# Ordering of the value matmuls and their PSUM read-out in the prompt MLA attention stage

A Trainium2 kernel in raw Bass, reviewed for correctness before it was run.

## The reference

~~~python
import jax, jax.numpy as jnp
from jax import lax
import numpy as np
D_MODEL = 1024
BATCH = 1
SEQ = 1024
DEPTH = 2
DEC_BATCH = 8
DEC_SEQ = 8
PAST_LEN = 8192
PAGE_SIZE = 128
GLA_HEADS = 4
GLA_DK = 32
GLA_DV = 64
GLA_WIDTH = GLA_HEADS * GLA_DV
GLA_LOWRANK = 16
GLA_GATE_TAU = 16.0
GLA_CHUNK = 32
LRU_WIDTH = 256
LRU_BLOCKS = 4
LRU_BLOCK_W = LRU_WIDTH // LRU_BLOCKS
CONV_WIDTH = 4
LRU_C = 8.0
MLA_HEADS = 8
MLA_NOPE = 64
MLA_ROPE = 32
MLA_V = 64
MLA_WIDTH = MLA_HEADS * MLA_V
MLA_Q_LORA = 256
MLA_KV_LORA = 128
ROPE_THETA = 10000.0
ATTN_Q_BLOCK = 128
MIX_WIDTH = GLA_WIDTH + LRU_WIDTH + MLA_WIDTH
D_FF = -(-8 * D_MODEL // (3 * 256)) * 256
DEEPNORM_ALPHA = (2.0 * DEPTH) ** 0.25
DEEPNORM_BETA = (8.0 * DEPTH) ** -0.25
IN_SIZES = (GLA_HEADS * GLA_DK, GLA_HEADS * GLA_DK, GLA_WIDTH, GLA_WIDTH, GLA_LOWRANK,
            LRU_WIDTH, LRU_WIDTH, MLA_Q_LORA, MLA_KV_LORA, MLA_ROPE)
IN_COLS = sum(IN_SIZES)
kernel_name = 'hybrid_gla_rglru_mla_deepnorm_adaln_step'
def _layer_norm(x, g, b, eps=1e-5):
    xf = x.astype(jnp.float32)
    mu = jnp.mean(xf, -1, keepdims=True)
    var = jnp.mean(jnp.square(xf - mu), -1, keepdims=True)
    return ((xf - mu) * lax.rsqrt(var + eps) * g + b).astype(x.dtype)
def _rms_norm(x, g, eps=1e-6):
    xf = x.astype(jnp.float32)
    return (xf * lax.rsqrt(jnp.mean(xf * xf, -1, keepdims=True) + eps) * g).astype(x.dtype)
def _rope(x, pos):
    half = MLA_ROPE // 2
    inv_freq = ROPE_THETA ** (-jnp.arange(half, dtype=jnp.float32) / half)
    ang = pos.astype(jnp.float32)[:, None] * inv_freq[None, :]
    ang = ang.reshape(ang.shape[0], *([1] * (x.ndim - 3)), half)
    cos, sin = jnp.cos(ang), jnp.sin(ang)
    xf = x.astype(jnp.float32)
    x1, x2 = xf[..., :half], xf[..., half:]
    return jnp.concatenate([x1 * cos - x2 * sin, x2 * cos + x1 * sin], -1).astype(x.dtype)
def _gla(q, k, v, logf, s0):
    B, T = q.shape[:2]
    C = GLA_CHUNK if T % GLA_CHUNK == 0 else T
    n = T // C
    def to_chunks(a):
        return a.astype(jnp.float32).reshape(B, n, C, *a.shape[2:]).transpose(1, 0, 3, 2, 4)
    causal = jnp.tril(jnp.ones((C, C), dtype=bool))[:, :, None]
    def step(s, inp):
        qb, kb, vb, gb = inp
        bcum = jnp.cumsum(gb, axis=2)
        diff = bcum[:, :, :, None, :] - bcum[:, :, None, :, :]
        decay = jnp.exp(jnp.where(causal, diff, -jnp.inf))
        attn = jnp.einsum('bhtk,bhsk,bhtsk->bhts', qb, kb, decay)
        o = jnp.einsum('bhts,bhsv->bhtv', attn, vb) + jnp.einsum('bhtk,bhkv->bhtv', qb * jnp.exp(bcum), s)
        b_last = bcum[:, :, -1:, :]
        s_new = jnp.exp(b_last[:, :, 0, :])[..., None] * s + jnp.einsum('bhsk,bhsv->bhkv', kb * jnp.exp(b_last - bcum), vb)
        return s_new, o
    s_fin, o = lax.scan(step, s0.astype(jnp.float32), (to_chunks(q), to_chunks(k), to_chunks(v), to_chunks(logf)))
    o = o.transpose(1, 0, 3, 2, 4).reshape(B, T, GLA_HEADS, GLA_DV)
    return o.astype(q.dtype), s_fin.astype(s0.dtype)
def _causal_conv(x, buf, w, b):
    T = x.shape[1]
    xp = jnp.concatenate([buf.astype(x.dtype), x], axis=1)
    y = b
    for kk in range(CONV_WIDTH):
        y = y + xp[:, kk:kk + T] * w[kk]
    return y, xp[:, T:]
def _block_diag(x, w):
    B, T, _ = x.shape
    return jnp.einsum('btnj,njk->btnk', x.reshape(B, T, LRU_BLOCKS, LRU_BLOCK_W), w).reshape(B, T, LRU_WIDTH)
def _rg_lru(x, h0, w_a, b_a, w_x, b_x, lam):
    xf = x.astype(jnp.float32)
    r = jax.nn.sigmoid((_block_diag(x, w_a) + b_a).astype(jnp.float32))
    i = jax.nn.sigmoid((_block_diag(x, w_x) + b_x).astype(jnp.float32))
    log_a = -LRU_C * r * jax.nn.softplus(-lam.astype(jnp.float32))
    a = jnp.exp(log_a)
    u = jnp.sqrt(-jnp.expm1(2.0 * log_a)) * (i * xf)
    u = u.at[:, 0].add(a[:, 0] * h0.astype(jnp.float32))
    def combine(lhs, rhs):
        a1, b1 = lhs
        a2, b2 = rhs
        return a1 * a2, a2 * b1 + b2
    _, h = lax.associative_scan(combine, (a, u), axis=1)
    return h.astype(x.dtype), h[:, -1].astype(h0.dtype)
def _mla_attend(q_lat, q_rope, ckv, kr, q_pos):
    B, T, H, L = q_lat.shape
    S = ckv.shape[1]
    qb = ATTN_Q_BLOCK if T % ATTN_Q_BLOCK == 0 else T
    nb = T // qb
    k_pos = jnp.arange(S, dtype=jnp.int32)
    scale = (MLA_NOPE + MLA_ROPE) ** -0.5
    def blocks(a):
        return a.reshape(B, nb, qb, *a.shape[2:]).swapaxes(0, 1)
    def one_block(args):
        ql, qr, qp = args
        s = (jnp.einsum('bqhl,bsl->bhqs', ql, ckv) + jnp.einsum('bqhr,bsr->bhqs', qr, kr)).astype(jnp.float32) * scale
        s = jnp.where((k_pos[None, :] <= qp[:, None])[None, None], s, -jnp.inf)
        p = jax.nn.softmax(s, axis=-1).astype(ckv.dtype)
        return jnp.einsum('bhqs,bsl->bqhl', p, ckv)
    o = lax.map(one_block, (blocks(q_lat), blocks(q_rope), q_pos.reshape(nb, qb)))
    return o.swapaxes(0, 1).reshape(B, T, H, L)
def _layer(x, ada, pos, s_gla, h_lru, conv_buf, past_ckv, past_kr, lw):
    (w_in, gla_w_gate, gla_b_gate, gla_norm_g, conv_w, conv_b, lru_w_a, lru_b_a, lru_w_x, lru_b_x, lru_lambda,
     mla_q_norm_g, mla_w_uq, mla_kv_norm_g, mla_w_uk, mla_w_uv, w_out, ln1_g, ln1_b,
     ffn_w_gu, ffn_w_down, ln2_g, ln2_b) = lw
    B, T, _ = x.shape
    shift1, scale1, gate1, shift2, scale2, gate2 = [a[:, None, :] for a in jnp.split(ada, 6, axis=-1)]
    h = x * (1 + scale1) + shift1
    split_at = [int(v) for v in np.cumsum(IN_SIZES)[:-1]]
    gq, gk, gv, gg, glr, lx, lgate, dq, dkv, kr_raw = jnp.split(h @ w_in, split_at, axis=-1)
    q = gq.reshape(B, T, GLA_HEADS, GLA_DK) * (GLA_DK ** -0.5)
    k = gk.reshape(B, T, GLA_HEADS, GLA_DK)
    v = gv.reshape(B, T, GLA_HEADS, GLA_DV)
    logf = jax.nn.log_sigmoid((glr @ gla_w_gate + gla_b_gate).astype(jnp.float32)) / GLA_GATE_TAU
    o, s_gla_new = _gla(q, k, v, logf.reshape(B, T, GLA_HEADS, GLA_DK), s_gla)
    o_gla = (_rms_norm(o, gla_norm_g) * jax.nn.silu(gg.reshape(B, T, GLA_HEADS, GLA_DV))).reshape(B, T, GLA_WIDTH)
    xc, conv_new = _causal_conv(lx, conv_buf, conv_w, conv_b)
    hseq, h_new = _rg_lru(xc, h_lru, lru_w_a, lru_b_a, lru_w_x, lru_b_x, lru_lambda)
    o_lru = jax.nn.gelu(lgate) * hseq
    q_all = jnp.einsum('btr,rhd->bthd', _rms_norm(dq, mla_q_norm_g), mla_w_uq)
    q_nope = q_all[..., :MLA_NOPE]
    q_rope = _rope(q_all[..., MLA_NOPE:], pos)
    ckv_new = _rms_norm(dkv, mla_kv_norm_g)
    kr_new = _rope(kr_raw, pos)
    if past_ckv is None:
        keys_c, keys_r = ckv_new, kr_new
    else:
        keys_c = jnp.concatenate([past_ckv.astype(x.dtype), ckv_new], axis=1)
        keys_r = jnp.concatenate([past_kr.astype(x.dtype), kr_new], axis=1)
    q_lat = jnp.einsum('bthn,lhn->bthl', q_nope, mla_w_uk)
    o_lat = _mla_attend(q_lat, q_rope, keys_c, keys_r, pos)
    o_mla = jnp.einsum('bthl,lhv->bthv', o_lat, mla_w_uv).reshape(B, T, MLA_WIDTH)
    mix = jnp.concatenate([o_gla, o_lru, o_mla], axis=-1) @ w_out
    x = _layer_norm(DEEPNORM_ALPHA * x + gate1 * mix, ln1_g, ln1_b)
    h2 = x * (1 + scale2) + shift2
    g_ff, u_ff = jnp.split(h2 @ ffn_w_gu, 2, axis=-1)
    f = (jax.nn.silu(g_ff) * u_ff) @ ffn_w_down
    x = _layer_norm(DEEPNORM_ALPHA * x + gate2 * f, ln2_g, ln2_b)
    return x, s_gla_new, h_new, conv_new, ckv_new, kr_new
def setup_inputs(seed: int = 0) -> dict:
    key = jax.random.key(seed)
    ks = iter(jax.random.split(key, 64))
    f32 = jnp.float32
    def nrm(shape, scale=1.0):
        return scale * jax.random.normal(next(ks), shape, f32)
    def gain(shape):
        return 1.0 + nrm(shape, 0.02)
    n_pages = PAST_LEN // PAGE_SIZE
    n_used = DEC_BATCH * n_pages
    n_phys = n_used + max(1, n_used // 4)
    inp = {}
    inp['x_prompt'] = nrm((BATCH, SEQ, D_MODEL))
    inp['x_sample'] = nrm((DEC_BATCH, DEC_SEQ, D_MODEL))
    inp['c_prompt'] = nrm((BATCH, D_MODEL))
    inp['c_sample'] = nrm((DEC_BATCH, D_MODEL))
    inp['state_gla'] = nrm((DEPTH, DEC_BATCH, GLA_HEADS, GLA_DK, GLA_DV), 0.5)
    inp['state_lru'] = nrm((DEPTH, DEC_BATCH, LRU_WIDTH), 0.5)
    inp['state_conv'] = nrm((DEPTH, DEC_BATCH, CONV_WIDTH - 1, LRU_WIDTH))
    inp['cache_ckv'] = nrm((DEPTH, n_phys, PAGE_SIZE, MLA_KV_LORA))
    inp['cache_krope'] = nrm((DEPTH, n_phys, PAGE_SIZE, MLA_ROPE))
    inp['page_table'] = jax.random.permutation(next(ks), n_phys)[:n_used].reshape(DEC_BATCH, n_pages).astype(jnp.int32)
    inp['ln_in_g'] = gain((D_MODEL,))
    inp['ln_in_b'] = nrm((D_MODEL,), 0.02)
    inp['w_ada'] = nrm((DEPTH, D_MODEL, 6 * D_MODEL), 0.5 * D_MODEL ** -0.5)
    inp['b_ada'] = nrm((DEPTH, 6 * D_MODEL), 0.02)
    inp['w_in'] = nrm((DEPTH, D_MODEL, IN_COLS), D_MODEL ** -0.5)
    inp['gla_w_gate'] = nrm((DEPTH, GLA_LOWRANK, GLA_HEADS * GLA_DK), GLA_LOWRANK ** -0.5)
    inp['gla_b_gate'] = nrm((DEPTH, GLA_HEADS * GLA_DK), 0.1)
    inp['gla_norm_g'] = gain((DEPTH, GLA_DV))
    inp['lru_conv_w'] = nrm((DEPTH, CONV_WIDTH, LRU_WIDTH), CONV_WIDTH ** -0.5)
    inp['lru_conv_b'] = nrm((DEPTH, LRU_WIDTH), 0.02)
    inp['lru_w_a'] = nrm((DEPTH, LRU_BLOCKS, LRU_BLOCK_W, LRU_BLOCK_W), LRU_BLOCK_W ** -0.5)
    inp['lru_b_a'] = nrm((DEPTH, LRU_WIDTH), 0.02)
    inp['lru_w_x'] = nrm((DEPTH, LRU_BLOCKS, LRU_BLOCK_W, LRU_BLOCK_W), LRU_BLOCK_W ** -0.5)
    inp['lru_b_x'] = nrm((DEPTH, LRU_WIDTH), 0.02)
    a_c = jax.random.uniform(next(ks), (DEPTH, LRU_WIDTH), f32, 0.9, 0.999)
    sig = a_c ** (1.0 / LRU_C)
    inp['lru_lambda'] = jnp.log(sig) - jnp.log1p(-sig)
    inp['mla_q_norm_g'] = gain((DEPTH, MLA_Q_LORA))
    inp['mla_w_uq'] = nrm((DEPTH, MLA_Q_LORA, MLA_HEADS, MLA_NOPE + MLA_ROPE), MLA_Q_LORA ** -0.5)
    inp['mla_kv_norm_g'] = gain((DEPTH, MLA_KV_LORA))
    inp['mla_w_uk'] = nrm((DEPTH, MLA_KV_LORA, MLA_HEADS, MLA_NOPE), MLA_KV_LORA ** -0.5)
    inp['mla_w_uv'] = nrm((DEPTH, MLA_KV_LORA, MLA_HEADS, MLA_V), MLA_KV_LORA ** -0.5)
    inp['w_out'] = nrm((DEPTH, MIX_WIDTH, D_MODEL), DEEPNORM_BETA * MIX_WIDTH ** -0.5)
    inp['ln1_g'] = gain((DEPTH, D_MODEL))
    inp['ln1_b'] = nrm((DEPTH, D_MODEL), 0.02)
    inp['ffn_w_gu'] = nrm((DEPTH, D_MODEL, 2 * D_FF), D_MODEL ** -0.5)
    inp['ffn_w_down'] = nrm((DEPTH, D_FF, D_MODEL), DEEPNORM_BETA * D_FF ** -0.5)
    inp['ln2_g'] = gain((DEPTH, D_MODEL))
    inp['ln2_b'] = nrm((DEPTH, D_MODEL), 0.02)
    return inp
def reference(x_prompt, x_sample, c_prompt, c_sample, state_gla, state_lru, state_conv, cache_ckv, cache_krope,
              page_table, ln_in_g, ln_in_b, w_ada, b_ada, w_in, gla_w_gate, gla_b_gate, gla_norm_g,
              lru_conv_w, lru_conv_b, lru_w_a, lru_b_a, lru_w_x, lru_b_x, lru_lambda,
              mla_q_norm_g, mla_w_uq, mla_kv_norm_g, mla_w_uk, mla_w_uv, w_out, ln1_g, ln1_b,
              ffn_w_gu, ffn_w_down, ln2_g, ln2_b):
    bp, tp, _ = x_prompt.shape
    bs, ts, _ = x_sample.shape
    n_pages = PAST_LEN // PAGE_SIZE
    dt = x_prompt.dtype
    pos_p = jnp.arange(tp, dtype=jnp.int32)
    pos_s = PAST_LEN + jnp.arange(ts, dtype=jnp.int32)
    zero_gla = jnp.zeros((bp, GLA_HEADS, GLA_DK, GLA_DV), dt)
    zero_h = jnp.zeros((bp, LRU_WIDTH), dt)
    zero_conv = jnp.zeros((bp, CONV_WIDTH - 1, LRU_WIDTH), dt)
    xp = _layer_norm(x_prompt, ln_in_g, ln_in_b)
    xs = _layer_norm(x_sample, ln_in_g, ln_in_b)
    cp = jax.nn.silu(c_prompt)
    cs = jax.nn.silu(c_sample)
    st_p, st_s = [], []
    for l in range(DEPTH):
        lw = (w_in[l], gla_w_gate[l], gla_b_gate[l], gla_norm_g[l], lru_conv_w[l], lru_conv_b[l],
              lru_w_a[l], lru_b_a[l], lru_w_x[l], lru_b_x[l], lru_lambda[l],
              mla_q_norm_g[l], mla_w_uq[l], mla_kv_norm_g[l], mla_w_uk[l], mla_w_uv[l], w_out[l],
              ln1_g[l], ln1_b[l], ffn_w_gu[l], ffn_w_down[l], ln2_g[l], ln2_b[l])
        ada_p = cp @ w_ada[l] + b_ada[l]
        ada_s = cs @ w_ada[l] + b_ada[l]
        xp, *sp = _layer(xp, ada_p, pos_p, zero_gla, zero_h, zero_conv, None, None, lw)
        past_ckv = cache_ckv[l][page_table].reshape(bs, n_pages * PAGE_SIZE, MLA_KV_LORA)
        past_kr = cache_krope[l][page_table].reshape(bs, n_pages * PAGE_SIZE, MLA_ROPE)
        xs, *ss = _layer(xs, ada_s, pos_s, state_gla[l], state_lru[l], state_conv[l], past_ckv, past_kr, lw)
        st_p.append(sp)
        st_s.append(ss)
    def stk(outs, j):
        return jnp.stack([o[j] for o in outs])
    return (xp, xs, stk(st_p, 0), stk(st_s, 0), stk(st_p, 1), stk(st_s, 1), stk(st_p, 2), stk(st_s, 2),
            stk(st_p, 3), stk(st_s, 3), stk(st_p, 4), stk(st_s, 4))
_drawn_inputs = setup_inputs
def setup_inputs(seed=0):
    import zlib
    import numpy as np
    out = dict(_drawn_inputs(seed))
    spreads = {}
    factors = {'cache_ckv': 8.0,
     'cache_krope': 8.0,
     'gla_norm_g': 8.0,
     'lru_b_a': 8.0,
     'lru_b_x': 7.569,
     'mla_q_norm_g': 8.0,
     'mla_w_uq': 4.73,
     'mla_kv_norm_g': 2.828,
     'mla_w_uk': 5.261}
    for name, (base, spread) in spreads.items():
        noise = np.random.default_rng([zlib.crc32(name.encode()), seed]).standard_normal(out[name].shape)
        drawn = base * np.exp(spread * noise) if base else spread * noise
        out[name] = __import__('jax').numpy.asarray(drawn.astype(out[name].dtype))
    for name, factor in factors.items():
        out[name] = (out[name] * factor).astype(out[name].dtype)
    return out
~~~

## The kernel before

This version failed with a data race:

~~~text
PsumBankConflict: PSUM bank conflict (core 0): PE WRITE(psum) and the earlier Activation READ(psum) both use PSUM bank 6, partitions 0-31, and nothing orders them: the earlier instruction is Activation instruction #265 and engine PE is only synchronized with Activation instructions through #262. Two engines may not access one 2048-byte PSUM bank within the same 32-partition quadrant at the same time, reads included and whether or not their bytes overlap (here partitions 0-127 on Activation and 0-63 on PE): the bank is one single-ported RAM per partition and the hardware does not arbitrate. On trn2 the NEFF runs to completion and NRT reports TRAINIUM_NC_ERROR_TYPE_PSUM_COLLISION (NRT_EXEC_COMPLETED_WITH_ERR, code 1004), a colliding read can return corrupted data and a colliding Activation or DVE write is mostly dropped; measured for every pairing of a PE write, an Activation read or write and a DVE read or write in one block, clean across quadrants and across banks. Order the two with a semaphore wait, or put them on different banks. (neuron-cc's scheduler fences such pairs, in a pass concourse does not run; Tile serializes the accesses to each PSUM bank.)
Prior Instruction I-5115 : ACT TensorCopy wait:S[o_in_psum]>=1 out=[dt.float32@hT_50_set+5248:[[8704, 128], [1, 128]]] in=[dt.float32@psum_set+3072:[[4096, 128], [1, 128]]]  update:S[o_read]++1
[cut]
~~~

Parts that the change does not touch are left out, as marked.

~~~python
from contextlib import ExitStack
import numpy as np
import concourse.bass as bass
from concourse import mybir
F32 = mybir.dt.float32
BF16 = mybir.dt.bfloat16
F32R = mybir.dt.float32r
I32 = mybir.dt.int32
ALU = mybir.AluOpType
ACT = mybir.ActivationFunctionType
AX = mybir.AxisListType
P = 128
D = 1024
KD = D // P
DEPTH = 2
assert DEPTH == 2
TP = 1024
SB, ST = 8, 8
TS = SB * ST
T = TP + TS
NBLK = 9
SMP = NBLK - 1
GROUPS = [(0, 384), (384, 384), (768, 320)]
PAST, PAGE = 8192, 128
H_GLA, DK, DV = 4, 32, 64
LOWRANK = 16
TAU = 16.0
GC = 32
LRU_C = 8.0
H, NOPE, ROPE, VD = 8, 64, 32, 64
HALF = ROPE // 2
QL, L = 256, 128
ROPE_THETA = 10000.0
DFF = 2816
NF = DFF // P
ALPHA = (2.0 * DEPTH) ** 0.25
SCALE = (NOPE + ROPE) ** -0.5
NEG = -1e30
NPG = PAST // PAGE
KT_N = PAST // P
NCH = 4
CT = 768
CA = 512
CB = LOWRANK + QL + L + ROPE
B_DQ, B_KV, B_KR = LOWRANK, LOWRANK + QL, LOWRANK + QL + L
Q_ADA, Q_LN1G, Q_LN1B, Q_LN2G, Q_LN2B = 0, 48, 56, 64, 72
Q_CW, Q_CB, Q_BA, Q_BX, Q_LAM, Q_N = 80, 88, 90, 92, 94, 96
M_SH1, M_SC1, M_G1, M_SH2, M_SC2, M_G2 = 0, 8, 16, 24, 32, 40
C_ID, C_GP, C_LP, C_MP, C_GS, C_LS, C_MS, C_BD = 0, 128, 388, 516, 644, 780, 844, 908
C_CM, C_ONE, C_SM, C_RT, C_RC, C_CS, C_RM, C_SEL, C_II, C_N = 1164, 1292, 1420, 1932, 2220, 3308, 3820, 3828, 3837, 3901
# ... lines 51 to 54 left out
def constants(n_phys):
# ... lines 56 to 75 left out
    pos = np.concatenate([np.arange(TP), PAST + np.tile(np.arange(ST), SB)]).astype(np.float32)
# ... lines 77 to 92 left out
def build(nc, a, out, n_phys):
    ctx = ExitStack()
    with ctx:
# ... lines 96 to 99 left out
        XT = at("xT", o_xt, [P, KD, T])
        HT = at("hT", o_ht, [P, KD, T])
        CST = at("consts", o_c, [P, C_N])
        o = o_c + up(C_N * 4)
        BC = at("causal_bf", o, [P, P], BF16)
        BI = at("ident_bf", o + 256, [P, P], BF16)
        o += 512
        CTT = at("cT", o, [P, KD, 9]); o += up(KD * 36)
        ADA = at("adaT", o, [P, 48, 9]); o += up(48 * 36)
        PRM = at("params", o, [P, Q_N]); o += up(Q_N * 4)
        EPS = at("eps", o, [P, 2]); o += up(32)
        IBASE = at("idx_base", o, [P, NCH + 1]); o += up(32)
        PT = at("page_of", o, [P, SB], I32); o += up(32)
        IDX = at("piece_row", o, [P, SB, NCH + 1], I32); o += up(SB * (NCH + 1) * 4)
        STT = at("stats", o, [P, 2, 2, 6]); o += up(96)
        MV = at("mean_var", o, [P, 2, 2]); o += up(32)
        SD = at("ln_std", o, [P, 2, 1]); o += up(32)
        RS = at("ln_rstd", o, [P, 2, 1]); o += up(32)
        TMPF = at("ffn_sample_tmp", o, [P, 2, TS]); o += up(2 * TS * 4)
        KRT = at("kr_sampleT", o, [ROPE, TS]); o += up(TS * 4)
# ... lines 120 to 123 left out
        GQT = at("gqT", o, [P, T]); o += up(T * 4)
        GKT = at("gkT", o, [P, T]); o += up(T * 4)
        LXP = at("lx_prompt", o, [P, 2, TP + 3]); o += up(2 * (TP + 3) * 4 + 8)
        LXS = at("lx_sample", o, [P, 2, SB, ST + 3]); o += up(2 * SB * (ST + 3) * 4)
        LG = at("lgateT", o, [P, 2, T]); o += up(2 * T * 4)
        TOKA = at("gv_gg", o, [P, NBLK, CA]); o += up(NBLK * CA * 4)
        o_tokb = o
        TOKB = at("glr_dq_dkv_kr", o, [P, NBLK, CB]); o += up(NBLK * CB * 4)
        r2 = -(-o // 64) * 64
        end = nc.sbuf_usable_end - base0
        Z = at("z", r1, [P, NBLK, D])
        assert r1 + NBLK * D * 4 <= end
        PSUM = ctx.enter_context(nc.psum_tensor("psum", [P, 8, 512], F32))
# ... lines 137 to 142 left out
        def sem(name):
            s = held[-1].enter_context(nc.semaphore(name))
            taken.append(s.num)
            return s
        def clear(numbers):
            numbers = sorted(numbers)
            while numbers:
                n = 1
                while n < len(numbers) and numbers[n] == numbers[0] + n:
                    n += 1
                nc.gpsimd.dma_reset(range(numbers[0], numbers[0] + n))
# ... lines 154 to 309 left out
        WADA = at("w_ada_first", o, [P, NA1, 4, KD, P]); o += NA1 * 4 * KD * P * 4
# ... lines 311 to 354 left out
        WAN = at("w_ada_pair", o_ht + 4 * T * 4, [P, 2, 2, KD, P])
        AEV = at("ada_rows", (end - 1024) // 32 * 32, [P, 256])
        ADA_PAIRS, ADA_BLK = 24, 3
# ... lines 358 to 382 left out
        HIN, HIL = at("h_in_hi", o_hi, [P, KD, T]), at("h_in_lo", o_ht, [P, KD, T])
        o_in = o_hi + KD * T * 4
        WAR, WAL = at("w_in_A", o_in, [P, KD, CA]), at("w_in_A_lo", o_in, [P, KD, CA])
        WAH = at("w_in_A_hi", r1, [P, KD, CA])
# ... lines 387 to 390 left out
        WBR, WBL = at("w_in_B", o_tokb - KD * CB * 4, [P, KD, CB]), at("w_in_B_lo", o_tokb - KD * CB * 4, [P, KD, CB])
        o_b1 = o_in + KD * CA * 4
        WBH1 = at("w_in_B_hi_1", o_b1, [P, KD - KB0, CB])
        assert o_b <= o_tokb - KD * CB * 4 and o_b1 + (KD - KB0) * CB * 4 <= end and o_b1 + KD * P * 4 <= end
        o_raw = (o_b1, o_in, o_in + KD * P * 4)
        o_thi = (o_small, o_in + 2 * KD * P * 4, o_in + 3 * KD * P * 4)
        WTR = [at(f"w_in_T_{i}", o, [P, KD, P]) for i, o in enumerate(o_raw)]
        WTL = [at(f"w_in_T_lo_{i}", o, [P, KD, P]) for i, o in enumerate(o_raw)]
        WTH = [at(f"w_in_T_hi_{i}", o, [P, KD, P]) for i, o in enumerate(o_thi)]
        def stage_in():
# ... lines 401 to 410 left out
            with nc.Block() as block:
# ... lines 412 to 429 left out
                def _(pe):
# ... lines 431 to 448 left out
                    for g in range(8, len(items)):
                        kind, i, n = items[g]
                        pe.wait_ge(s_ev[g % 2], (g - 8) // 2 + 1)
                        if kind == "T" and n == 0:
                            pe.wait_ge(s_tl, i + 1)
                        for k in range(KD):
                            if kind == "A" and i == 0:
                                pe.wait_ge(s_al, k + 1)
                            ins = part(g, k)
                        ins.then_inc(s_mm, 1)
                def read(eng, par, g):
                    def put(o, i, scale=None):
                        if scale is not None and par == 0:
                            return eng.mul(o, i, scale)
                        if scale is not None:
# ... lines 464 to 488 left out
                def _(act):
# ... lines 490 to 500 left out
                    for g in range(len(items)):
                        if g == GT0 - 6:
                            split(0)
                        elif g >= GT0 and (g - GT0) % 3 == 0 and (g - GT0) // 3 + 1 < NT:
                            split((g - GT0) // 3 + 1)
                        if g % 2 == 0:
                            read(act, 0, g)
                @block.vector
                def _(dve):
# ... lines 510 to 522 left out
                    for g in range(len(items)):
                        if g == GT0 - 6:
                            split(0)
                        elif g >= GT0 and (g - GT0) % 3 == 0 and (g - GT0) // 3 + 1 < NT:
                            split((g - GT0) // 3 + 1)
                        if g % 2 == 1:
# ... lines 529 to 534 left out
        XC = at("xc", o, [P, 2, T]); o += up(2 * T * 4)
        LR = at("lru_r", o, [P, 2, T]); o += up(2 * T * 4)
        LI = at("lru_i", o, [P, 2, T]); o += up(2 * T * 4)
        LA = at("lru_a", o, [P, 2, T]); o += up(2 * T * 4)
        LF = at("lru_f", o, [P, 2, T]); o += up(2 * T * 4)
        WLRU = at("w_lru", o, [P, 2, 2, P]); o += up(4 * P * 4)
        CVS = at("conv_state", o, [P, 2, SB, 3]); o += up(2 * SB * 3 * 4)
        CVO = at("conv_new", o, [P, 2, 9, 3]); o += up(2 * 27 * 4 + 8)
        H0 = at("lru_h0", o, [P, 2, SB]); o += up(2 * SB * 4)
        HN = at("lru_hn", o, [P, 2, 9]); o += up(72 + 24)
        SPL = at("softplus", o, [P, 2, 2]); o += up(32)
# ... lines 546 to 667 left out
        GB = at("log_forget", o, [P, NBLK, P]); o += up(NBLK * P * 4)
        GX = at("gla_tmp", o, [P, NBLK, H_GLA * DV]); o += up(NBLK * 256 * 4)
        OG = at("gla_o", o, [P, NBLK, H_GLA * DV]); o += up(NBLK * 256 * 4)
        EX = at("gla_exps", o, [P, 5, P]); o += up(5 * P * 4)
        EG = at("gla_chunk_decay", o, [P, 2, 8]); o += up(64)
        QB = at("gla_q_blocks", o, [P, H_GLA, P]); o += up(512 * 4)
        KP = at("gla_k_prime", o, [P, P]); o += up(512)
        Q2 = at("gla_q_inter", o, [P, P]); o += up(512)
        K2 = at("gla_k_inter", o, [P, P]); o += up(512)
        AM = at("gla_attn", o, [P, H_GLA, P]); o += up(2048)
        SR = at("gla_state_ring", o, [P, 5, 256]); o += up(5 * 1024)
        SS0 = at("gla_sample_states", o, [P, SB, 256]); o += up(SB * 1024)
        UM = at("gla_update", o, [P, 2, 256]); o += up(2048)
        Q2M = at("gla_q_by_seq", o, [P, SB, TS]); o += up(SB * TS * 4)
        K2M = at("gla_k_by_seq", o, [TS, SB, P]); o += up(SB * P * 4)
        GLT = at("glrT", o, [LOWRANK, 2, P]); o += up(1024)
        WG = at("gla_w_gate", o, [LOWRANK, P]); o += up(512)
        BG = at("gla_b_gate", o, [1, P]); o += up(512)
        GN = at("gla_norm_g", o, [P, DV]); o += up(256)
        GS = at("gla_rms", o, [P, NBLK * H_GLA]); o += up(NBLK * 16)
        assert o <= end, (o, end)
        def stage_gla():
# ... lines 690 to 702 left out
            UB = (4, 5, 2)
# ... lines 704 to 937 left out
        QLAT = at("q_latT", o, [P, SB, H, ST]); o += up(TS * H * 4)
        QRB = at("q_rope_blocks", o, [P, SB, 2, H, ST]); o += up(SB * 2 * 64 * 4)
        CKS = at("ckv_sample", o, [TS, P]); o += up(512)
        WUV = at("w_uv", o, [P, H * VD]); o += up(H * VD * 4)
        SNEW = at("scores_new", o, [H * ST, SB, TS]); o += up(SB * TS * 4)
        o_keep = o
        HP = H // 2
        V = at("v", o, [P, SMP, H * VD]); o += up(SMP * H * VD * 4)
        PTT = at("probsT", o, [P, 4, TP]); o += up(4 * TP * 4)
# ... lines 947 to 949 left out
        SQ = at("mla_sq", o, [P, NBLK, L])
        QNT = at("q_normT", o, [P, 2, T]); o += up(2 * T * 4)
        CKT = at("ckvT", o, [P, T]); o += up(T * 4)
        SQJ = at("mla_sq_q", o, [P, NBLK, QL])
        QT = at("qT", o, [P, 4, T]); o += up(4 * T * 4)
        KT = at("kT", o, [96, 4, TP]); o += up(4 * TP * 4)
        WUQ = at("w_uq", o, [P, 2, H, P]); o += up(2 * H * P * 4)
        WUK1 = at("w_uk_1", o, [P, 4 * NOPE]); o += up(4 * NOPE * 4)
        assert o <= end, (o, end)
        PR = at("probs", o_tokb, [P, 3, TP])
        assert 3 * TP * 4 <= r2 - o_tokb
        WUKT = at("w_ukT", o_ht + 7 * T * 4, [NOPE, H, P])
        assert H * P <= T
        o = o_small
        KRN = at("kr_turned", o, [P, NBLK, ROPE]); o += up(NBLK * ROPE * 4)
        RQ = at("mla_rms", o, [P, 2, NBLK]); o += up(2 * NBLK * 4 + 8)
        GQ = at("mla_q_norm", o, [P, QL]); o += up(QL * 4)
        GK = at("mla_kv_norm", o, [P, L]); o += up(L * 4)
        NM = at("mla_neg_max", o, [P, 2]); o += up(32)
        SUMS = at("mla_sums", o, [P, 4]); o += up(32)
        RTMP = at("rope_tmp", o, [P, 384]); o += up(384 * 4)
        assert o <= r1
        def stage_mla_prompt():
# ... lines 973 to 980 left out
            s_sc, s_mx, s_ex, s_rc, s_pn = (sem(x) for x in (
                "scores_in_psum", "max_ready", "probs_ready", "sum_inverted", "probs_scaled"))
            s_pt, s_pc, s_o, s_or = (sem(x) for x in ("probs_turned", "probsT_ready", "o_in_psum", "o_read"))
            s_sn, s_nc = sem("scores_new_psum"), sem("scores_new_kept")
            turns = [("w", 0, 0), ("w", 1, 0), ("k", 0, 0), ("k", 1, 0), ("k", 2, 0), ("c", 0, 0), ("c", 1, 0), ("c", 2, 0)]
# ... lines 986 to 990 left out
            QORD = (7, 0, 6, 1, 5, 2, 4, 3)
            items = [(hp, qb, f) for hp in range(HP) for qb in QORD for f in range(2)]
            NI, PER = len(items), 2 * SMP
            proj = [("k", 0, 0), ("k", 1, 0)] + [("q", n, f) for f in range(2) for n in range(3)] + [("l", 0, 0), ("l", 0, 1)]
            NPJ = len(proj)
# ... lines 996 to 1014 left out
            with nc.Block() as block:
# ... lines 1016 to 1059 left out
                def _(pe):
# ... lines 1061 to 1066 left out
                                ins = pe.transpose(bank(g % 8)[0:NOPE, h * P:h * P + P],
                                                   (WUK0, WUK1)[i][:, h * NOPE:h * NOPE + NOPE], ident)
                        elif kind == "k":
                            pe.wait_ge(s_kr, 1)
                            for x, b in enumerate(blocks(i)):
                                ins = pe.transpose(bank(g % 8)[0:ROPE, x * P:x * P + rows(b)], KRN[0:rows(b), b, :],
                                                   CST[0:rows(b), C_ID:C_ID + rows(b)])
                        else:
                            pe.wait_ge(s_kv if kind == "c" else s_dq, blocks(i)[-1] + 1)
                            lo = B_KV if kind == "c" else B_DQ + c * P
                            for x, b in enumerate(blocks(i)):
                                ins = pe.transpose(bank(g % 8)[:, x * P:x * P + rows(b)], TOKB[0:rows(b), b, lo:lo + P],
                                                   CST[0:rows(b), C_ID:C_ID + rows(b)])
                        ins.then_inc(s_t, 1)
                    pe.wait_ge(s_inv, 16)
                    for blk in range(SMP):
                        if blk == 0:
                            pe.wait_ge(*turn_read(6))
                            pe.wait_ge(*turn_read(7))
                        else:
                            pe.wait_ge((s_va, s_vd)[(blk - 1) % 2], (blk - 1) // 2 + 1)
                        pe.matmul(bank(6 + blk % 2), CKT[:, blk * P:blk * P + P], WUV, start=True,
                                  stop=True).then_inc(s_v, 1)
                    pe.wait_ge(s_va, SMP // 2)
                    pe.wait_ge(s_vd, SMP // 2)
                    pe.wait_ge(s_ta, len(t_act))
                    pe.wait_ge(s_td, len(t_dve))
                    pe.wait_ge(s_inq, 16)
                    def project(i):
                        hp, j = order[i]
                        kind, n, f = proj[j]
                        prev = before(i)
                        if prev is not None:
                            pe.wait_ge(s_pa, prev + 1)
                            if prev in on_dve:
                                pe.wait_ge(s_pd, on_dve.index(prev) + 1)
                        ps = bank(pbank(i))
                        if kind == "q":
                            t0, w = GROUPS[n]
                            for k in range(2):
                                ins = pe.matmul(ps[:, 0:w], WUQ[:, k, 2 * hp + f, :], QNT[:, k, t0:t0 + w],
                                                start=(k == 0), stop=(k == 1))
                        elif kind == "k":
                            ins = pe.matmul(ps, (WUK0, WUK1)[hp // 2][:, (hp % 2) * P:(hp % 2) * P + P],
                                            CKT[:, n * 512:n * 512 + 512], start=True, stop=True)
                        else:
                            pe.wait_ge(s_pa, hp * NPJ + proj.index(("q", 2, f)) + 1)
                            ins = pe.matmul(ps[:, 0:TS], WUKT[:, 2 * hp + f, :], QT[0:NOPE, 2 * (hp % 2) + f, TP:T],
                                            start=True, stop=True)
                        ins.then_inc(s_pj, 1)
                    def scores(i):
                        hp, qb, f = items[i]
                        s = 2 * (hp % 2) + f
                        if i >= 2:
                            pe.wait_ge(s_ex, i - 1)
                        if i % PER == 0:
                            if i == 0:
                                pe.wait_ge(s_kx, 1)
                            pe.wait_ge(s_pa, (hp + 1) * NPJ)
                            pe.wait_ge(s_pd, (hp + 1) * 8)
                            pe.wait_ge(s_rp, (hp + 1) * 6)
                        q = QT[0:96, s, qb * P:qb * P + P]
                        nk = (qb + 1) * P
                        for b in range(-(-nk // 512)):
                            w = min(512, nk - 512 * b)
                            last = 512 * b + w == nk
                            o_ = bank(2 * (i % 2) + b)
                            ins = pe.matmul(o_[:, 0:w], q, KT[:, s, 512 * b:512 * b + w], start=True, stop=not last)
                            if last:
                                ins = pe.matmul(o_[:, w - P:w], BI, BC, start=False, stop=True)
                        ins.then_inc(s_sc, 1)
                    def turn(i):
                        pe.wait_ge(s_pn, i + 1)
                        for t in t_of[i]:
                            _, j0, n = tb[t]
                            if t >= 2:
                                pe.wait_ge(s_pc, t - 1)
                            for j in range(n):
                                ins = pe.transpose(bank(4 + t % 2)[:, j * P:j * P + P],
                                                   PR[:, i % 3, (j0 + j) * P:(j0 + j) * P + P], ident)
                            ins.then_inc(s_pt, 1)
                    def values(m):
                        hp, qb, _ = items[2 * m]
                        pe.wait_ge(s_pc, t_of[2 * m + 1][-1] + 1)
                        if m >= 4:
                            pe.wait_ge(s_or, m - 3)
                        for j in range(qb + 1):
                            for f in range(2):
                                h = 2 * hp + f
                                ins = pe.matmul(bank(6)[64 * f:64 * f + 64, (m % 4) * P:(m % 4) * P + P],
                                                V[:, j, h * VD:h * VD + VD], PTT[:, (2 * m + f) % 4, j * P:j * P + P],
                                                start=(j == 0), stop=(j == qb), skip_group_check=True)
                        ins.then_inc(s_o, 1)
                    for i in range(NPJ):
                        project(i)
                    for i in range(NI + 4):
                        if i < NI:
                            scores(i)
                        if i >= 4 and i % 2 == 0:
                            values(i // 2 - 2)
                        for hp, j in pj_at.get(i, []):
                            project(hp * NPJ + j)
                        if 2 <= i < NI + 2:
                            turn(i - 2)
                    values(NI // 2 - 1)
                    pe.wait_ge(s_pa, len(order))
                    pe.wait_ge(s_z, 2 + H)
                    for b in range(SB):
                        pe.matmul(bank(7)[0:64, b * TS:b * TS + TS], QLAT[:, b].rearrange("p h t -> p (h t)"),
                                  CKT[:, TP:T], start=True, stop=False)
                        pe.matmul(bank(7)[0:64, b * TS:b * TS + TS], QRB[0:ROPE, b, 0].rearrange("p h t -> p (h t)"),
                                  KRT, start=False, stop=True).then_inc(s_sn, 1)
                def turned(eng, copy, g):
                    kind, i, c = turns[g]
                    eng.wait_ge(s_t, g + 1)
                    ps = bank(g % 8)
                    t0 = 4 * i * P
                    w = min(512, T - t0)
                    if kind == "w":
                        ins = copy(WUKT[:, 4 * i:4 * i + 4, :].rearrange("p h k -> p (h k)"), ps[0:NOPE, :])
                    elif kind == "k" and i == 2:
                        ins = copy(KRT, ps[0:ROPE, 0:w])
                    elif kind == "k":
                        ins = copy(KT[64:96, 0, t0:t0 + w], ps[0:ROPE, 0:w])
                    elif kind == "c":
                        ins = copy(CKT[:, t0:t0 + w], ps[:, 0:w])
                    else:
                        ins = copy(QNT[:, c, t0:t0 + w], ps[:, 0:w])
                    return ins
                def scores_item(i):
                    return (items[i][1] + 1) * P
                @block.scalar
                def _(act):
                    act.wait_ge(s_z, 1)
                    for blk in range(NBLK):
                        ins = act.activation(SQJ[:, blk, :], TOKB[:, blk, B_DQ:B_DQ + QL], ACT.Square, accum_out=RQ[:, 0, blk:blk + 1])
                        if blk == 4:
                            act.wait_ge(s_sq, 1)
                            act.activation(RQ[:, 1], RQ[:, 1], ACT.Sqrt, scale=1.0 / L, bias=EPS[:, 1:2]).then_inc(s_rt, 1)
                    ins.then_inc(s_sq, 1)
                    act.wait_ge(s_sq, 2)
                    act.activation(RQ[:, 0], RQ[:, 0], ACT.Sqrt, scale=1.0 / QL, bias=EPS[:, 1:2]).then_inc(s_rt, 1)
                    for g in t_act:
                        turned(act, act.copy, g).then_inc(s_ta, 1)
                    for blk in range(0, SMP, 2):
                        act.wait_ge(s_v, blk + 1)
                        act.copy(V[:, blk, :], bank(6)).then_inc(s_va, 1)
                    def read(i):
                        hp, j = order[i]
                        kind, n, f = proj[j]
                        act.wait_ge(s_pj, i + 1)
                        ps = bank(pbank(i))
                        if hp >= 2 and j == 0:
                            act.wait_ge(s_sc, (hp - 1) * PER)
                        if kind == "q":
                            t0, w = GROUPS[n]
                            ins = act.copy(QT[0:NOPE, 2 * (hp % 2) + f, t0:t0 + w], ps[0:NOPE, 0:w])
                        elif kind == "k":
                            ins = act.copy(KT[0:NOPE, 2 * (hp % 2), n * 512:n * 512 + 512], ps[0:NOPE, :])
                        else:
                            ins = act.copy(QLAT[:, :, 2 * hp + f, :], ps[:, 0:TS].rearrange("p (b t) -> p b t", b=SB))
                        ins.then_inc(s_pa, 1)
                    def keep(m):
                        hp, qb, _ = items[2 * m]
                        act.wait_ge(s_o, m + 1)
                        act.copy(HT[:, 4 + hp, qb * P:qb * P + P],
                                 bank(6)[:, (m % 4) * P:(m % 4) * P + P]).then_inc(s_or, 1)
                    def scale(i):
                        act.wait_ge(s_rc, i + 1)
                        v = PR[:, i % 3, 0:scores_item(i)]
                        act.mul(v, v, SUMS[:, i % 4:i % 4 + 1]).then_inc(s_pn, 1)
                    for i in range(NPJ):
                        read(i)
                    act.wait_ge(s_out, 64)
                    for i in range(NI):
                        nk = scores_item(i)
                        act.wait_ge(s_mx, i + 1)
                        if i >= 3:
                            act.wait_ge(s_pt, t_of[i - 3][-1] + 1)
                        act.activation(PR[:, i % 3, 0:nk], bank(2 * (i % 2), 2)[:, 0:nk], ACT.Exp,
                                       bias=NM[:, i % 2:i % 2 + 1], accum_out=SUMS[:, i % 4:i % 4 + 1]).then_inc(s_ex, 1)
                        if i:
                            scale(i - 1)
                        if i >= 5 and i % 2:
                            keep((i - 5) // 2)
                        for hp, j in pj_at.get(i, []):
                            read(hp * NPJ + j)
                    scale(NI - 1)
                    for m in range((NI - 5) // 2, NI // 2):
                        keep(m)
                @block.vector
                def _(dve):
                    lk = chain(dve, "mla_dve")
                    dve.wait_ge(s_z, 1)
                    kv = TOKB[:, :, B_KV:B_KV + L]
                    lk(dve.tensor_tensor(SQ, kv, kv, ALU.mult))
                    dve.tensor_reduce(RQ[:, 1], SQ, AX.X, ALU.add).then_inc(s_sq, 1)
                    cos = CST[:, C_RT:C_RT + NBLK * 32].rearrange("p (b x) -> p b x", b=NBLK)[:, :, 0:HALF]
                    sin = CST[:, C_RT:C_RT + NBLK * 32].rearrange("p (b x) -> p b x", b=NBLK)[:, :, HALF:32]
                    x1, x2 = TOKB[:, :, B_KR:B_KR + HALF], TOKB[:, :, B_KR + HALF:B_KR + ROPE]
                    k1, k2 = KRN[:, :, 0:HALF], KRN[:, :, HALF:ROPE]
                    s1 = RTMP[:, 0:NBLK * HALF].rearrange("p (b x) -> p b x", b=NBLK)
                    s2 = RTMP[:, NBLK * HALF:2 * NBLK * HALF].rearrange("p (b x) -> p b x", b=NBLK)
                    dve.tensor_tensor(k1, x1, cos, ALU.mult)
                    dve.tensor_tensor(s1, x2, sin, ALU.mult)
                    dve.tensor_tensor(k2, x2, cos, ALU.mult)
                    lk(dve.tensor_tensor(s2, x1, sin, ALU.mult))
                    dve.tensor_tensor(k1, k1, s1, ALU.subtract)
                    dve.tensor_tensor(k2, k2, s2, ALU.add).then_inc(s_kr, 1)
                    dve.wait_ge(s_ing, 32)
                    dve.tensor_scalar(GQ, GQ, SCALE, None, ALU.mult).then_inc(s_gs, 1)
                    dve.wait_ge(s_rt, 1)
                    lk(dve.reciprocal(RQ[:, 1], RQ[:, 1]))
                    for blk in range(NBLK):
                        dve.scalar_tensor_tensor(kv[:, blk, :], kv[:, blk, :], RQ[:, 1, blk:blk + 1], GK,
                                                 ALU.mult, ALU.mult).then_inc(s_kv, 1)
                    dve.wait_ge(s_rt, 2)
                    lk(dve.reciprocal(RQ[:, 0], RQ[:, 0]))
                    dve.wait_ge(s_gs, 1)
                    for blk in range(NBLK):
                        dq = TOKB[:, blk, B_DQ:B_DQ + QL]
                        dve.scalar_tensor_tensor(dq, dq, RQ[:, 0, blk:blk + 1], GQ, ALU.mult, ALU.mult).then_inc(s_dq, 1)
                    dve.wait_ge(s_kv, NBLK)
                    dve.tensor_copy(CKS, kv[0:TS, SMP, :])
                    for g in t_dve:
                        turned(dve, dve.tensor_copy, g).then_inc(s_td, 1)
                    for blk in range(1, SMP, 2):
                        dve.wait_ge(s_v, blk + 1)
                        dve.tensor_copy(V[:, blk, :], bank(7)).then_inc(s_vd, 1)
                    def read(i):
                        hp, j = order[i]
                        kind, n, f = proj[j]
                        if kind == "l":
                            return
                        dve.wait_ge(s_pj, i + 1)
                        ps = bank(pbank(i))
                        if hp >= 2 and j == 0:
                            dve.wait_ge(s_sc, (hp - 1) * PER)
                        if kind == "k":
                            dve.tensor_copy(KT[0:NOPE, 2 * (hp % 2) + 1, n * 512:n * 512 + 512],
                                            ps[NOPE:P, :]).then_inc(s_pd, 1)
                            return
                        t0, w = GROUPS[n]
                        s, x = 2 * (hp % 2) + f, on_pool.index(i)
                        if x:
                            dve.wait_ge(s_rp, x)
                        if hp >= 2 and n == 0:
                            dve.wait_ge(s_z, 2 + 2 * (hp - 1) + f)
                        dve.tensor_tensor(QT[64:96, s, t0:t0 + w], ps[64:96, 0:w],
                                          CST[64:96, C_RC + t0:C_RC + t0 + w], ALU.mult)
                        dve.tensor_tensor(RTMP[64:96, 0:w], ps[96:128, 0:w],
                                          CST[96:128, C_RC + t0:C_RC + t0 + w], ALU.mult).then_inc(s_pd, 1)
                    def maximum(i):
                        dve.wait_ge(s_sc, i + 1)
                        if i >= 2:
                            dve.wait_ge(s_ex, i - 1)
                        dve.tensor_reduce(NM[:, i % 2:i % 2 + 1], bank(2 * (i % 2), 2)[:, 0:scores_item(i)], AX.X,
                                          ALU.max, negate=True).then_inc(s_mx, 1)
                    def invert(i):
                        dve.wait_ge(s_ex, i + 1)
                        dve.reciprocal(SUMS[:, i % 4:i % 4 + 1], SUMS[:, i % 4:i % 4 + 1]).then_inc(s_rc, 1)
                    def take(i):
                        for t in t_of[i]:
                            _, j0, n = tb[t]
                            dve.wait_ge(s_pt, t + 1)
                            if i >= 4:
                                dve.wait_ge(s_o, (i - 4) // 2 + 1)
                            dve.tensor_copy(PTT[:, i % 4, j0 * P:(j0 + n) * P],
                                            bank(4 + t % 2)[:, 0:n * P]).then_inc(s_pc, 1)
                    for i in range(NPJ):
                        read(i)
                    for i in range(NI + 2):
                        if i < NI:
                            maximum(i)
                        if 1 <= i <= NI:
                            invert(i - 1)
                        for hp, j in pj_at.get(i, []):
# ... lines 1344 to 1350 left out
        NSL = 6
        PW = KT_N * L // NCH
        TN = KT_N // NCH
        NS = SB * NCH
        PG = at("pages", o, [P, NSL, PW]); o += up(NSL * PW * 4)
        PK = at("pages_kr", o, [P, 2, KT_N * ROPE]); o += up(2 * KT_N * ROPE * 4)
# ... lines 1357 to 1359 left out
        PD = at("dec_probs", o, [P, 2, 2, 4 * P]); o += up(2 * 8 * P * 4)
        PDT = at("dec_probsT", o, [P, 2, 2, 4, P]); o += up(2 * 8 * P * 4)
        assert o <= end, (o, end)
        o = o_small
        ACC = at("o_running", o, [P, SB, L]); o += up(SB * L * 4)
        NMR = at("dec_neg_max", o, [P, SB, NCH + 1]); o += up(SB * (NCH + 1) * 4)
        MXD = at("dec_max", o, [P, 2, 1]); o += up(8)
        ALR = at("dec_rescale", o, [P, NS]); o += up(NS * 4)
        LSP = at("dec_sum_part", o, [P, NS]); o += up(NS * 4)
        LTD = at("dec_sum", o, [P, SB]); o += up(SB * 4)
        FND = at("dec_final", o, [P, 2, SB]); o += up(2 * SB * 4)
        HMX = at("dec_half_max", o, [SB, 3, P]); o += up(3 * P * 4)
        assert o <= r1
        SN2 = at("scores_new_shifted", o_pd, [TS, SB, TS])
        PNT = at("probs_newT", o_pd + TS * SB * 4, [TS, SB, TS])
        OLT = at("o_latT", o_keep, [P, SB, H, ST])
        def stage_mla_sample():
# ... lines 1377 to 1388 left out
            KG, A_GROUPS, D_GROUPS = 5, (0, 1, 3), (2, 4)
# ... lines 1390 to 1394 left out
            with nc.Block() as block:
# ... lines 1396 to 1419 left out
                def _(pe):
                    def keys(s):
                        b, c = divmod(s, NCH)
                        pe.wait_ge(s_pg[s % NSL], 16 * (s // NSL + 1))
                        for i in range(KG):
                            n = KG * s + i
                            if n >= 3:
                                pe.wait_ge(*kept(n - 3))
                            if i == 4 and c == 0:
                                pe.wait_ge(s_pk[b % 2], 16 * (b // 2 + 1))
                            for j in range(4):
# ... lines 1431 to 1607 left out
        MXH, MXL = at("mix_hi", o, [P, KD, T]), at("mix_lo", o_ht, [P, KD, T]); o += up(KD * T * 4)
        WOH = at("w_out_hi", o, [P, KD, D]); o += KD * D * 4
        WOR, WOL = at("w_out", o, [P, KD, D]), at("w_out_lo", o, [P, KD, D]); o += KD * D * 4
        TMPR = at("sample_tmp", o, [P, 2, TS]); o += 2 * TS * 4
# ... lines 1612 to 1658 left out
        PARTS = [(0, 6), (6, 12), (12, 17), (17, NF)]
        NKU = 6
        NSW = 3
        o = r1
        HH = at("h_hi", o, [P, KD, T]); o += up(KD * T * 4)
        HL = at("h_lo", o_ht, [P, KD, T])
        UH = at("ffn_act_hi", o, [P, NKU, T]); o += up(NKU * T * 4)
        UT, UL = at("ffn_act", o, [P, NKU, T]), at("ffn_act_lo", o, [P, NKU, T]); o += up(NKU * T * 4)
        WRAW, WLO = at("w_ffn", o, [P, NSW, KD, P]), at("w_ffn_lo", o, [P, NSW, KD, P]); o += up(NSW * KD * P * 4)
        WHI = at("w_ffn_hi", o, [P, NSW, KD, P]); o += up(NSW * KD * P * 4)
        assert o <= end, (o, end)
        SGT = at("silu_tmp", o_small, [P, 3, 384])
        def stage_ffn():
# ... lines 1672 to 1680 left out
            NPC = len(pieces)
# ... lines 1682 to 1688 left out
            with nc.Block() as block:
# ... lines 1690 to 1701 left out
                def _(pe):
                    for g, (i, n) in enumerate(gg):
# ... lines 1704 to 1710 left out
                        for k in range(nk):
                            if g == 0:
                                pe.wait_ge(s_hl, k + 1)
                            if kind == "d" and c == 0:
                                pe.wait_ge(s_ul, 3 * (f0 + k) + n + 1)
                            ins = three_passes(pe, bank(g % 8)[:, 0:w], WHI[:, i % NSW, k, :], WLO[:, i % NSW, k, :],
                                               xh[:, k, t0:t0 + w], xl[:, k, t0:t0 + w], k == 0, k == nk - 1)
                        ins.then_inc(s_mm, 1)
                def order(split, group):
                    split(0)
                    split(1)
                    for g, (i, n) in enumerate(gg):
                        group(g, i, n)
                        if n == 0 and i + 2 < NPC:
                            split(i + 2)
                @block.scalar
# ... lines 1727 to 1783 left out
        CROW = at("c_rows", r2, [9, D])
        SROW = at("silu_rows", r2 + D * 4, [9, D])
# ... lines 1786 to 1860 left out
def kernel(**inputs):
# ... lines 1862 to 1925 left out
    for k, v in arrays.items():
        v = np.ascontiguousarray(v)
        sent[f"in_{k}"] = v
        a[k] = nc.dram_tensor(f"in_{k}", v.shape, mybir.dt.from_np(v.dtype), kind="ExternalInput").ap()
    for k, shape in outs.items():
        out[k] = nc.dram_tensor(f"out_{k}", shape, F32, kind="ExternalOutput").ap()
# ... lines 1932 to 1946 left out
~~~

## The change

All value products of the prompt attention share PSUM bank 6, one 128-column quarter per item pair. The change makes the tensor engine start a pair's product only after the scalar engine has copied the previous pair out, so the two engines should never be in the bank together. The copy moves to the head of the scalar engine's trip, before the exponential, so that the stricter wait costs little. The range of the closing copies is adjusted to match.

~~~diff
--- before.py
+++ after.py
@@ -1147,10 +1147,10 @@
                             ins.then_inc(s_pt, 1)
                     def values(m):
                         hp, qb, _ = items[2 * m]
                         pe.wait_ge(s_pc, t_of[2 * m + 1][-1] + 1)
-                        if m >= 4:
-                            pe.wait_ge(s_or, m - 3)
+                        if m:
+                            pe.wait_ge(s_or, m)
                         for j in range(qb + 1):
                             for f in range(2):
                                 h = 2 * hp + f
                                 ins = pe.matmul(bank(6)[64 * f:64 * f + 64, (m % 4) * P:(m % 4) * P + P],
@@ -1239,21 +1239,21 @@
                         read(i)
                     act.wait_ge(s_out, 64)
                     for i in range(NI):
                         nk = scores_item(i)
+                        if i >= 5 and i % 2:
+                            keep((i - 5) // 2)
                         act.wait_ge(s_mx, i + 1)
                         if i >= 3:
                             act.wait_ge(s_pt, t_of[i - 3][-1] + 1)
                         act.activation(PR[:, i % 3, 0:nk], bank(2 * (i % 2), 2)[:, 0:nk], ACT.Exp,
                                        bias=NM[:, i % 2:i % 2 + 1], accum_out=SUMS[:, i % 4:i % 4 + 1]).then_inc(s_ex, 1)
                         if i:
                             scale(i - 1)
-                        if i >= 5 and i % 2:
-                            keep((i - 5) // 2)
                         for hp, j in pj_at.get(i, []):
                             read(hp * NPJ + j)
                     scale(NI - 1)
-                    for m in range((NI - 5) // 2, NI // 2):
+                    for m in range((NI - 1 - 5) // 2 + 1, NI // 2):
                         keep(m)
                 @block.vector
                 def _(dve):
                     lk = chain(dve, "mla_dve")
~~~

## The check

The check is the build for the chip, then a run in the instruction-level simulator with its race detector on. The run must end, and the outputs must be finite and agree with the reference within bounds. The ways it can end:

A. it passes
B. a data race: two accesses to the same memory (SBUF, PSUM or DRAM) that nothing orders, a PSUM bank conflict among them
C. a semaphore race: a wait that different increments can meet, or an increment or clear that is not ordered with a wait and can change what the wait sees
D. deadlock or hang: instructions wait on each other for ever, whether the build finds the cycle, the simulator stops, or the run times out
E. NaN or inf turns up in an output or on the way
F. wrong values: finite, but they differ from the reference by more than the check allows
G. a read of memory that was never written or still holds another tile's data, or an access out of bounds
H. the build refuses the kernel: no space, an operand or instruction that the hardware rules do not allow, or a check of the builder such as low-precision accumulation
I. the chip stops the program with an error

## The review, before the run

**Sizes.** `HP = 4`, `QORD` has 8 entries and `f` takes 2 values, so `NI = 64`. There are 32 pairs, m = 0..31.

**The reported conflict (closed).** PE `values(1)` wrote bank 6 while ACT `keep(0)` read it. Now `values(m)` waits `s_or >= m`, which means keep(0..m-1) have finished. In the other direction `keep(m)` waits `s_o >= m+1`, carried by the last matmul of `values(m)`. If each m runs once on each engine, the two strictly alternate.

**ACT counts.** In the loop `keep((i - 5) // 2)` runs for odd i = 5..63, giving m = 0..29. The tail `range((NI - 1 - 5) // 2 + 1, NI // 2)` is 30, 31. Each m runs once, so `s_or` ends at 32. The old tail began at 29 and repeated `keep(29)`; under the new exact wait that extra count would have mattered, and it is gone.

**PE counts.** The loop is `for i in range(NI + 4)`, so i runs 0..67. `values(i // 2 - 2)` runs at even i = 4..66, which gives m = 0..31, with i = 66 giving 31. After the loop comes `values(NI // 2 - 1)`, which is `values(31)` again. PE therefore makes 33 calls, and `s_o` reaches 33.

**What orders the second `values(31)`.** It waits on `s_pc`, already met, and on `s_or >= 31`, already met by `keep(30)` before the first `values(31)`. Nothing makes it wait for `keep(31)`.

Meanwhile `keep(31)` is released by `s_o >= 32`, from the first `values(31)`. It reads `bank(6)[:, 384:512]` over 128 partitions. The second call has qb = 3, so it issues 8 matmuls into the same columns, partitions 0-63 and 64-127, the first of each half with `start=True`.

PE is synchronized with ACT only through `keep(30)`, and ACT with PE only through the first `values(31)`. Whichever access is simulated first, the other is unordered. The bytes and the bank × quadrant are the same. The Trainium skill's page "PSUM — Partial Sum Buffer" says that a PE write and a ScalarE read in one bank and quadrant collide and are not arbitrated. Recomputing the same numbers does not excuse it.

**Deadlock.**
- `keep` at ACT trip i (odd) needs `values` from PE trip i-1.
- That call needs take(i-4), hence turn(i-4) at PE trip i-2, hence scale(i-4). It also needs `scores(i-1)`, which needs exp(i-3). ACT has done all of this before trip i.
- `values(m)` at PE trip 2m+4 needs `keep(m-1)` at the start of ACT trip 2m+3, which needs only PE trip 2m+2.
- In the tail, `values(30)` needs `keep(29)` at ACT trip 63, and `values(31)` needs `keep(30)` after `scale(63)`. No cycle was found.

**Checked and found safe.**
- Score banks 0-3: `scores(i)` waits `s_ex >= i-1`, and exp(i-2) follows maximum(i-2).
- Banks 4-5: a turn waits `s_pc >= t-1`, so the group two back has been copied.
- `PTT`: four slots; `take(i)` waits `s_o >= (i-4)//2+1`, so the pair that used the slot is done.
- `PR`: three slots; exp(i) waits for turn(i-3).
- Bank 6 at entry: `s_va`, `s_vd` and the first projections' `s_pa`/`s_pd` are waited for before scores(0).
- Accumulation: f = 0 and f = 1 lie in different quadrants, and the previous pair's group has ended before the next `start=True`.
- Shapes, dtypes and SBUF placement are unchanged.
- Semaphore sources: only PE raises `s_o` and only ACT raises `s_or`, so the surplus `s_o` count satisfies no wait falsely.

**Least trusted place.** The end of the PE program: the loop bound `NI + 4` together with the trailing `values(NI // 2 - 1)`. Parts of the DVE loop and `pbank`/`pj_at` are not shown, but they cannot order this pair, because PE executes no wait on `keep(31)` before the repeat.

Chances: A 6%, B 87%, C 1%, D 3%, E 0.5%, F 1%, G 0.5%, H 0.5%, I 0.5%.

Forecast: B.

## The result

The version failed with a data race.

~~~text
PsumBankConflict: PSUM bank conflict (core 0): Activation READ(psum) and the earlier PE WRITE(psum) both use PSUM bank 6, partitions 0-31, and nothing orders them: the earlier instruction is PE instruction #2300 and engine Activation is only synchronized with PE instructions through #2293. Two engines may not access one 2048-byte PSUM bank within the same 32-partition quadrant at the same time, reads included and whether or not their bytes overlap (here partitions 0-63 on PE and 0-127 on Activation): the bank is one single-ported RAM per partition and the hardware does not arbitrate. On trn2 the NEFF runs to completion and NRT reports TRAINIUM_NC_ERROR_TYPE_PSUM_COLLISION (NRT_EXEC_COMPLETED_WITH_ERR, code 1004), a colliding read can return corrupted data and a colliding Activation or DVE write is mostly dropped; measured for every pairing of a PE write, an Activation read or write and a DVE read or write in one block, clean across quadrants and across banks. Order the two with a semaphore wait, or put them on different banks. (neuron-cc's scheduler fences such pairs, in a pass concourse does not run; Tile serializes the accesses to each PSUM bank.)
Prior Instruction I-4999 :  PE Matmult out=[dt.float32@psum_set+3456:[[4096, 64], [1, 128]]] in=[dt.float32@probsT_135_set+2432:[[4096, 128], [1, 128]], dt.float32@v_134_set+1920:[[4096, 128], [1, 64]]] start_tensor_calc=False stop_tensor_calc=True tile_size=(128, 64) tile_position=(0, 0) 
Current Instruction I-5528 : ACT TensorCopy wait:S[o_in_psum]>=32 out=[dt.float32@hT_50_set+8000:[[8704, 128], [1, 128]]] in=[dt.float32@psum_set+3456:[[4096, 128], [1, 128]]]  update:S[o_read]++1
~~~

## The repair

A later version passed the same check. Against the failing version:

~~~diff
--- before.py
+++ after.py
@@ -1162,19 +1162,18 @@
                     for i in range(NI + 4):
                         if i < NI:
                             scores(i)
                         if i >= 4 and i % 2 == 0:
                             values(i // 2 - 2)
                         for hp, j in pj_at.get(i, []):
                             project(hp * NPJ + j)
                         if 2 <= i < NI + 2:
                             turn(i - 2)
-                    values(NI // 2 - 1)
                     pe.wait_ge(s_pa, len(order))
                     pe.wait_ge(s_z, 2 + H)
                     for b in range(SB):
                         pe.matmul(bank(7)[0:64, b * TS:b * TS + TS], QLAT[:, b].rearrange("p h t -> p (h t)"),
                                   CKT[:, TP:T], start=True, stop=False)
                         pe.matmul(bank(7)[0:64, b * TS:b * TS + TS], QRB[0:ROPE, b, 0].rearrange("p h t -> p (h t)"),
                                   KRT, start=False, stop=True).then_inc(s_sn, 1)
                 def turned(eng, copy, g):
                     kind, i, c = turns[g]
~~~

## Why

The prompt attention stage has `NI` = 64 items, so 32 pairs, m = 0..31. PE is meant to compute each pair's product once in bank 6, and ACT to copy it out once.

**The count on PE.** In `for i in range(NI + 4)`, i runs 0..67. The line `if i >= 4 and i % 2 == 0` calls `values(i // 2 - 2)` for i = 4..66, so m = 0..31, all 32 pairs. After the loop the program calls `values(NI // 2 - 1)`, which is `values(31)` a second time.

**What the second call waits for.** `pe.wait_ge(s_pc, …)` was met for the first call. `if m: pe.wait_ge(s_or, m)` asks for 31, which the first call already needed. So nothing holds the repeat until `keep(31)` has read. Between the two calls PE does nothing that `keep(31)` gates: at i = 66 `turn` is past its bound, and i = 67 is odd.

**What releases the reader.** `keep(31)` waits `s_o >= 32`, which the first `values(31)` raises. From then on the ACT read and the eight matmuls of the repeat (qb = 3, so 4 × 2) are unordered.

**The message fits in each number.**
- Bank 6 starts at element 6 × 512 = 3072, and m % 4 = 3 adds 384, giving `psum_set+3456` on both sides.
- The ACT instruction waits `S[o_in_psum]>=32` and writes `hT_50_set+8000` = 7 × 1088 + 3 × 128, which is hp = 3, qb = 3. It is `keep(31)`.
- The PE instruction reads `v_134_set+1920` = 3 × 512 + 6 × 64, so j = 3, h = 6, f = 0. `probsT_135_set+2432` = 2 × 1024 + 3 × 128 agrees. This is the seventh of the eight matmuls of a `values(31)` call.
- ACT is synchronized through PE #2293 and the conflict is with #2300. With one instruction per matmul, #2293 is the last of the first call, the repeat is #2294 to #2301, and its seventh is #2300. The eighth writes partitions 64-127, so #2300 is the latest write in partitions 0-31.

**The change itself.** The repeat was there before the change; the earlier version stopped sooner, at another conflict in bank 6. The new wait `s_or >= m` makes PE and ACT alternate for pairs 0..31. The new tail, `range((NI - 1 - 5) // 2 + 1, NI // 2)`, gives 30 and 31, where the old one started at 29 and repeated `keep(29)`. Neither can guard an extra call with an m already used.

**The repair.** It deletes the one line `values(NI // 2 - 1)`. The first `values(31)` is then PE's last write to these columns in the stage, and `keep(31)` is ordered behind it by `s_o >= 32`. The PE code shown after the loop writes only bank 7, and a projection in trips 66 or 67 would have no reader on ACT, whose loop ends at 63. This is a cure: the deleted call recomputed a product already made, and no wait shown uses the 33rd increment of `s_o`. No other line is touched, and the repaired version passed, so the stricter wait and the moved `keep` stand as they are.

Making the repeat wait for `s_or >= 32` should also order the two, but only to write a result that nobody reads (not run).

The evidence does not show how far the two accesses would overlap in time on a device, nor whether a value would come out wrong.

## On a chip

It can do harm on a chip: the Trainium skill's page "PSUM — Partial Sum Buffer" reports that a TensorE write and a ScalarE read in one bank and quadrant at once end with status 1004 and that the colliding reader mostly gets wrong data. Even without a collision, the code lets `keep(31)` read partial sums, because the repeat's first matmul in each half overwrites the columns with `start=True`. That the two overlap in time is likely, since the end of the first call releases both, but no run on a device is shown.

## The review in hindsight

The review was right in letter and in place. The deciding step was to count the calls on both engines separately instead of trusting the symmetric waits: "i = 66 giving 31. After the loop comes `values(NI // 2 - 1)`, which is `values(31)` again."

It then asked what the surplus call waits for, found `s_or >= 31` already met, and stated the limits of synchronization: ACT with PE only through the first `values(31)`. The tool reports the same boundary, at PE #2293.

It also closed off the tempting excuse that the repeat writes the same numbers. Its count of the ACT tail, with the repeated `keep(29)` removed, holds up: with the old tail, `s_or` would have reached 31 before `keep(30)`, and the exact wait of `values(31)` would have passed too early. The run and the repair show no flaw in the argument.

## What to carry to other kernels

When two engines take turns through a pair of counting semaphores, list the index of every call on each side, the calls after the loop included, and check that each index occurs exactly once. A repeated writer index finds its wait already met, so unless another wait orders it, it runs unordered against the reader that the first call released. When a loop bound is stretched to drain a pipeline, look for an epilogue call that the longer loop already covers. Writing the same values again is no excuse in PSUM: a PE write and a ScalarE read in one bank and quadrant that nothing orders still conflict.
